# A change to a kernel

A Trainium2 kernel in Tile. Each change is traced through the code before it is run; then its result is given, and at the end why.

## The inputs

From the reference program:

~~~python
D_MODEL = 1024
BATCH = 1
SEQ = 2048
DEPTH = 1
MEM_LEN = 256
RMS_EPS = 1e-6
RW_HEADS = 8
RW_HEAD_DIM = 64
RW_WIDTH = RW_HEADS * RW_HEAD_DIM
DECAY_LORA = 64
AAA_LORA = 64
LNX_EPS = 64e-5
L2_EPS = 1e-12
SW_HEADS = 8
SW_KV_HEADS = 2
SW_GROUP = SW_HEADS // SW_KV_HEADS
SW_HEAD_DIM = 64
SW_WIDTH = SW_HEADS * SW_HEAD_DIM
SW_KV_WIDTH = SW_KV_HEADS * SW_HEAD_DIM
WINDOW = 128
BLOCK = 128
ROPE_THETA = 10000.0
NEG_INF = -1e30
X_HEADS = 4
X_HEAD_DIM = 128
X_WIDTH = X_HEADS * X_HEAD_DIM
N_BRANCHES = 3
IN_SPLITS = (RW_WIDTH, RW_WIDTH, RW_WIDTH, DECAY_LORA, AAA_LORA, RW_WIDTH,
             SW_WIDTH, SW_KV_WIDTH, SW_KV_WIDTH, SW_WIDTH,
             X_WIDTH, X_WIDTH,
             N_BRANCHES * D_MODEL)
IN_WIDTH = sum(IN_SPLITS)
kernel_name = 'hybrid_rwkv7_swa_sink_memxattn_gated'
~~~

The reference program's inputs, by name, type and shape:

~~~text
x: float32 [1, 2048, 1024]
mem: float32 [1, 256, 1024]
positions: int32 [1, 2048]
norm_g: float32 [1, 1024]
mem_norm_g: float32 [1, 1024]
w_in: float32 [1, 1024, 7552]
mu_rkv: float32 [1, 3, 512]
mu_wa: float32 [1, 2, 64]
w0: float32 [1, 512]
w2: float32 [1, 64, 512]
a0: float32 [1, 512]
a2: float32 [1, 64, 512]
k_k: float32 [1, 512]
k_a: float32 [1, 512]
r_k: float32 [1, 8, 64]
lnx_g: float32 [1, 512]
lnx_b: float32 [1, 512]
q_norm_g: float32 [1, 64]
k_norm_g: float32 [1, 64]
sinks: float32 [1, 8]
xq_norm_g: float32 [1, 128]
xk_norm_g: float32 [1, 128]
w_mem_kv: float32 [1, 1024, 1024]
w_proj_a: float32 [1, 512, 1024]
w_proj_b: float32 [1, 512, 1024]
w_proj_c: float32 [1, 512, 1024]
w_out: float32 [1, 1024, 1024]
~~~

## The kernel

This version passes the check below. Parts that the changes do not touch are left out, as marked.

~~~python
import math
from contextlib import ExitStack
import numpy as np
import concourse.bass as bass
import concourse.tile as tile
from concourse import mybir
F32 = mybir.dt.float32
F32R = mybir.dt.float32r
BF16 = mybir.dt.bfloat16
I32 = mybir.dt.int32
AF = mybir.ActivationFunctionType
ALU = mybir.AluOpType
AX = mybir.AxisListType
PSUM = bass.MemoryType.PSUM
T, D, M = 2048, 1024, 256
TB = 512
NG = 12
NRT = 6
SCRATCH = 1024
RAW = 3
C = 64
NC_ = TB // C
EPS = 1e-6
DEC = 0.5 * math.exp(-0.5)
PACE = [[[1.0] * 120, [1.42] * 120] for _ in range(2)]
B_R, B_K, B_V, B_WA, B_ZA, B_Q, B_SK, B_SV, B_ZB, B_XQ, B_ZC, B_G = 0, 4, 8, 12, 13, 17, 21, 22, 23, 27, 31, 35
PV = {}
_n = 0
for _name, _w in (("norm_g", 8), ("mem_norm_g", 8), ("mu_r", 4), ("mu_k", 4), ("mu_v", 4), ("mu_wa", 1),
                  ("w0", 4), ("a0", 4), ("k_k", 4), ("k_a", 4), ("r_k", 4), ("lnx_g", 4), ("lnx_b", 4),
                  ("q_g", 1), ("k_g", 1), ("xq_g", 1), ("xk_g", 1)):
    PV[_name] = (_n, _w)
    _n += _w
NPV = _n
LAT = {"PE": 200, "DVE": 45, "ACT": 35, "POOL": 80, "SP": 30}
NAMES = {mybir.EngineType.PE: "PE", mybir.EngineType.DVE: "DVE", mybir.EngineType.Activation: "ACT",
         mybir.EngineType.Pool: "POOL", mybir.EngineType.SP: "SP"}
class Step:
    def __init__(self, ins, masks):
        self.ins, self.eng = ins, NAMES[ins.engine]
        self.reads, self.writes = ([self.region(a.bass_ap, masks) for a in aps if getattr(a, "bass_ap", None) is not None]
                                   for aps in (ins.ins, ins.outs))
        self.reads, self.writes = ([r for r in l if r] for l in (self.reads, self.writes))
        self.before, self.after, self.opens, self.end = set(), [], [], None
        self.bytes = 512 * self.n((self.writes + self.reads)[0]) if self.is_dma() else 0
        getattr(self, "cost_" + ("SP" if self.bytes else self.eng))()
    def is_dma(self):
        return isinstance(self.ins, mybir.InstDMA)
    @staticmethod
    def region(ap, masks):
        t, dims = ap.tensor, tuple(tuple(d) for d in ap.ap)
        if not hasattr(t, "source_name"):
            return None
        if t._space != bass.MemoryType.SB:
            return t.name, 1, 1, dims, t._space == PSUM, ap.dtype
        row = math.prod(list(t.shape)[1:])
        key = dims, ap.offset, row
        if key not in masks:
            p, f = divmod(ap.offset, row)
            m = 1 << f
            for st, n in reversed(dims[1:]):
                if st:
                    m = sum(m << st * i for i in range(n)) if st * n < 4096 else -1
            masks[key] = sum(1 << q for q in range(p // 32, (p + dims[0][1] - 1) // 32 + 1)), m
        return (t.name, *masks[key], dims, False, ap.dtype)
    def n(self, r):
        return math.prod(d[1] for d in r[3][1:])
    def cost_PE(self):
        out, mov, w = self.writes[0], *self.reads[:2]
        n = self.n(out)
        self.tile = tuple(128 if r[3][0][1] > 64 else 64 if r[3][0][1] > 32 else 32 for r in (mov, out))
        self.dense = mov[5] == F32R
        if self.dense:
            self.busy = 14 + 0.424 * n
        elif self.ins.is_transpose:
            self.busy = 108 if self.tile[0] == 128 else 55
        elif self.tile[1] == 128:
            self.busy = 223 + max(0, n - 128) * 1.7 if self.tile[0] == 128 else 62 + max(0, n - 64) * 0.8
        else:
            self.busy = 32 if self.tile[1] == 32 else max(58, 0.86 * n)
        self.dur = max(270, self.busy + 160)
    def cost_ACT(self):
        r = self.reads[0]
        self.dur = (170 if r[4] else 206) + 0.83 * self.n(r) + 90 * (len(self.reads) - 1 + len(self.writes) - 1)
        self.busy = self.dur - 85
    def cost_DVE(self):
        r, two = self.reads[0] if self.reads else self.writes[0], sum(self.n(x) > 1 for x in self.reads) > 1
        slow = two or r[4] or type(self.ins).__name__ not in ("InstTensorScalarPtr", "InstTensorCopy", "InstMemset")
        self.dur = 155 + (1.05 if slow else 0.53) * self.n(r) + 30 * (len(self.reads) - 1)
        self.busy = max(60, self.dur - 85)
    def cost_POOL(self):
        n = self.n(self.writes[0])
        two = len(self.reads) > 1
        self.dur = (1300 if n > 256 else 900 if n > 64 else 450 + 150 * n) if two else 180 + 0.8 * n
        self.busy = self.dur + 80
    def cost_SP(self):
        self.dur, self.busy = 2200, 420
def steps(instructions, manual, ahead=1000):
    out, masks, seen, byname, opener = [], {}, {}, {}, {}
    for ins in instructions:
        if isinstance(ins, mybir.BassTilePoolBoundary):
            continue
        s = Step(ins, masks)
        for rs, w in ((s.reads, False), (s.writes, True)):
            for name, parts, words, _, psum, _ in rs:
                s.before |= {q for q, w2, p2, m2 in seen.get(name, ()) if (w or w2 or psum) and q is not s and p2 & parts and m2 & words}
        for name, parts, words, *_ in s.reads:
            seen.setdefault(name, []).append((s, False, parts, words))
        for name, parts, words, *_ in s.writes:
            old = seen.setdefault(name, [])
            old[:] = [x for x in old if x[0] is s or x[2] & ~parts or x[3] & ~words] + [(s, True, parts, words)]
        s.before |= {byname[x] for x in manual.get(ins.name, ())}
        s.before |= {opener.setdefault(r[0], s) for r in s.writes + s.reads} - {s}
        for b in s.before:
            b.after.append(s)
        byname[ins.name] = s
        s.rank = len(out)
        if any(r[0].startswith("whl") and (s.bytes or r[5] == F32R) for r in s.writes):
            s.rank = max(s.rank - ahead, min(s.rank, 15))
        if s.eng != "PE" and any(r[4] for r in s.reads):
            s.rank -= 600
        if s.eng == "DVE" and s.writes and s.writes[0][0].startswith(("ibc", "Yi")):
            s.rank += 500
        out.append(s)
    return out
class Tag:
    def __init__(self, bufs):
        self.free, self.queue = [None] * bufs, []
def lay_out(tc, todo):
    metas = {tag: meta.bufs for p in tc.info.pools if p.space != bass.MemoryType.DRAM for tag, meta in p.tag_meta.items()}
    source = {t.name: t.source_name for t in tc.info.tiles}
    tags = {tag: Tag(b) for tag, b in metas.items()}
    users, opened = {}, set()
    for s in todo:
        for name in {r[0] for r in s.reads + s.writes}:
            users.setdefault(name, []).append(s)
        for r in s.writes:
            if source[r[0]] in tags and r[0] not in opened:
                opened.add(r[0])
                s.opens.append(r[0])
                tags[source[r[0]]].queue.append(r[0])
    left = {name: len(u) for name, u in users.items()}
    heads = {tag: 0 for tag in tags}
    clock = {e: 0.0 for e in NAMES.values()}
    ready, parked = {e: {} for e in clock}, set()
    orders = {e: [] for e in clock}
    missing = {s: len(s.before) for s in todo}
    def seen_by(s, b):
        if b.eng == s.eng:
            return 0 if s.eng == "PE" else b.end + 30
        return b.end + LAT[s.eng]
    def room(s):
        at = 0.0
        for name in s.opens:
            t = tags[source[name]]
            if t.queue[heads[source[name]]] != name or not t.free:
                return None
            old = t.free[0]
            if old:
                at = max([at] + [seen_by(s, b) for b in last[old].values()])
        return at
    def offer(s):
        at = room(s)
        if at is None:
            parked.add(s)
            ready[s.eng].pop(s, None)
        else:
            parked.discard(s)
            ready[s.eng][s] = max([at] + [seen_by(s, b) for b in s.before])
    last = {name: {} for name in users}
    for s in todo:
        if not missing[s]:
            offer(s)
    tile, fp32, wires = (128, 128), False, 0
    for _ in todo:
        best = None
        for e, rs in ready.items():
            if rs:
                at = max(clock[e], min(rs.values()))
                if best is None or at < best[0]:
                    best = at, e
        at, e = best
        can = [s for s, t in ready[e].items() if t <= at]
        s = min(can, key=lambda s: s.rank)
        if e == "PE":
            if tile != (128, 128) and s.tile != tile:
                s = min(can, key=lambda s: (s.tile != tile, s.rank))
            if s.tile != tile:
                at += 95
            clock[e] = at + s.busy
            if s.dense and fp32:
                clock[e] += 95
            elif s.tile != tile and s.tile[1] < 128:
                clock[e] += 49
            tile, fp32 = s.tile, not s.dense
        else:
            clock[e] = at + s.busy
        s.end = at + s.dur
        if s.bytes:
            wires = s.end = max(wires, s.end) + s.bytes / 330
        del ready[e][s]
        orders[e].append(s)
        again = set()
        for name in s.opens:
            tag = source[name]
            tags[tag].free.pop(0)
            heads[tag] += 1
            again.add(tag)
        for name in {r[0] for r in s.reads + s.writes}:
            if e not in last[name] or last[name][e].end < s.end:
                last[name][e] = s
            left[name] -= 1
            if not left[name] and source[name] in tags:
                tags[source[name]].free.append(name)
                again.add(source[name])
        for a in s.after:
            missing[a] -= 1
            if not missing[a]:
                offer(a)
        if again:
            for a in [a for rs in (parked, *ready.values()) for a in rs if any(source[n] in again for n in a.opens)]:
                offer(a)
    return orders
def order(tc, manual):
    orders = lay_out(tc, steps(list(tc.nc.cur_bb.bb.instructions), manual))
    how = mybir.DependencyInfo(mybir.DependencyClass.NoSync, mybir.DependencyReason.DATA)
    for l in orders.values():
        for a, b in zip(l, l[1:]):
            tc.add_manual_dep(b.ins, a.ins.name, how, reason="order")
def build(tc, A, nsb=4):
    nc = tc.nc
    es = ExitStack()
    V, S, G, PE = nc.vector, nc.scalar, nc.gpsimd, nc.tensor
    def pool(name, bufs, **kw):
        return es.enter_context(tc.tile_pool(name=name, bufs=bufs, **kw))
    fp = pool("fp", 1)
    hp = pool("hp", 1)
    wp = pool("wp", 8)
    rp = pool("rp", 1)
    yp = pool("yp", 4)
    mp = pool("mp", 9)
    gp_ = pool("gp", NG)
    bp = pool("bp", 1)
    cp = pool("cp", 1)
    xp = pool("xp", 1)
    def g2(dt=F32, shape=(128, TB)):
        return gp_.tile(list(shape), dt, name="g2")
    ps = pool("ps", 1, space=PSUM)
    def mm_ps():
        return ps.tile([128, 512], F32, name="mm", bufs=2)
    def rw_ps():
        return ps.tile([128, 512], F32, name="rw", bufs=2)
    def s_ps():
        return ps.tile([128, 512], F32, name="as_", bufs=2)
    def o_ps():
        return ps.tile([128, 512], F32, name="oo", bufs=1)
    manual = {}
    def behind(later, earlier, done=False):
        manual.setdefault(later.ins.name, []).append(earlier.ins.name)
        tc.add_manual_dep(later.ins, earlier.ins.name, mybir.DependencyInfo(
            mybir.DependencyClass.Sync if done else mybir.DependencyClass.NoSync, mybir.DependencyReason.DATA), reason="order")
    def const(name, shape, src=None):
        t = (bp if name == "ident" else fp if name == "eye32" else cp).tile(shape, F32, name="c_" + name)
        nc.sync.dma_start(t, A[name] if src is None else src)
        return t
    mem0 = []
    for i in range(2):
        mem0.append([g2(), g2()])
        for u in range(2):
            nc.sync.dma_start(mem0[-1][u], A["mem"][i * 128:(i + 1) * 128, u * 512:(u + 1) * 512])
    ident = const("ident", [128, 128])
    pv = const("pv", [128, NPV])
    x0 = []
    for h in (0, 2):
        x0.append([])
        for i in (h, h + 1):
            x0[-1].append([])
            for u in range(2):
                xt = g2() if h else rp.tile([128, TB], F32, name="rt", bufs=NRT)
                nc.sync.dma_start(xt, A["x"][i * 128:(i + 1) * 128, u * 512:(u + 1) * 512])
                x0[-1][-1].append(xt)
    eye32 = const("eye32", [128, 32])
    bones = const("bones", [128, 2])
    ropec = const("ropec", [128, 2])
    nsink = const("sinks", [128, 8])
    gmask = cp.tile([128, 128], BF16, name="gmask")
    amask = bp.tile([128, 256], BF16, name="amask")
    def pcol(name, i=0):
        o, w = PV[name]
        return pv[:, o + i:o + i + 1]
    def pcols(name):
        o, w = PV[name]
        return pv[:, o:o + w]
    dv = fp.tile([128, 64], F32, name="dv")
    DV = {}
    def derive(name, w):
        o = sum(x[1] for x in DV.values())
        DV[name] = (o, w)
        return dv[:, o:o + w]
    def dcol(name, i=0):
        return dv[:, DV[name][0] + i:DV[name][0] + i + 1]
    for nm in ("mu_r", "mu_k", "mu_v", "mu_wa"):
        V.tensor_scalar(derive("o" + nm, PV[nm][1]), pcols(nm), -1.0, 1.0, op0=ALU.mult, op1=ALU.add)
    for nm in ("w0", "a0", "k_k", "k_a", "lnx_g", "lnx_b", "r_k"):
        V.tensor_scalar(derive("h" + nm, 4), pcols(nm), 0.5, None, op0=ALU.mult)
    V.tensor_scalar(derive("ohk_a", 4), pcols("k_a"), -0.5, 1.0, op0=ALU.mult, op1=ALU.add)
    V.tensor_tensor(derive("xg", 1), pcol("xq_g"), pcol("xk_g"), op=ALU.mult)
    V.tensor_scalar(nsink, nsink, -1.0, None, op0=ALU.mult)
    smask = bp.tile([128, TB], BF16, name="smask")
    G.memset(smask, 1.0)
    G.memset(smask.rearrange("p (c t) -> p c t", t=C)[:, :, 0], 0.0)
    mhalf = cp.tile([128, 32], F32, name="mhalf")
    G.memset(mhalf, -0.5)
    def rpow(out, in_, add, scale=1.0):
        if scale == 1.0:
            G.tensor_scalar(out, in_, add, None, op0=ALU.add)
        else:
            G.tensor_scalar(out, in_, scale, add, op0=ALU.mult, op1=ALU.add)
        n = out.shape[-1]
        G.tensor_tensor(out, out, mhalf[:, :n], op=ALU.pow)
    dp = pool("dp", 1, space=bass.MemoryType.DRAM)
    kept = {}
    def wblock(src, key=None):
        w = wp.tile([128, 2, 512], F32R, name="whl")
        if key in kept:
            nc.sync.dma_start(w.bitcast(F32), kept[key])
            return w[:, 0], w[:, 1]
        raw = wp.tile([128, 512], F32, name="raw", bufs=RAW)
        nc.sync.dma_start(raw, src)
        S.activation(w[:, 0], raw, AF.Copy)
        V.tensor_tensor(w[:, 1], raw, w[:, 0].bitcast(F32), op=ALU.subtract)
        if key is not None and nsb > 1:
            kept[key] = dp.tile([128, 2, 512], F32, name=f"k{len(kept)}")
            nc.sync.dma_start(kept[key], w.bitcast(F32))
        return w[:, 0], w[:, 1]
    def wtiles(src, k, key=None):
        for b in range(2):
            hi, lo = (t.rearrange("p (k c) -> p k c", k=k // 2) for t in wblock(src[:, b * 512:(b + 1) * 512], key and key + (b,)))
            for j in range(k // 2):
                yield hi[:, j], lo[:, j]
    def gemm3(out, pairs):
        n = len(pairs)
        for i, ((lh, ll), (rh, rl)) in enumerate(pairs):
            PE.matmul(out, lh, rh, start=i == 0, stop=False)
            PE.matmul(out, lh, rl, start=False, stop=False)
            PE.matmul(out, ll, rh, start=False, stop=i == n - 1)
    def norm_T(ntile, g, hi, lo, rows):
        ss = xp.tile([128, 4, 2], F32, name="ss", bufs=2)
        rs = xp.tile([128, 4], F32, name="rs", bufs=2)
        for h in range(0, ntile, 2):
            xs = rows[h // 2]
            for i, xt in zip((h, h + 1), xs):
                for u in range(2):
                    sq = rp.tile([128, 512], BF16, name="ibc", bufs=2)
                    if u:
                        V.tensor_tensor_reduce(sq, xt[u], xt[u], 1.0, 0.0, ALU.mult, ALU.add, ss[:, i, u:u + 1])
                    else:
                        S.activation(sq, xt[u], AF.Square, accum_out=ss[:, i, u:u + 1])
            V.tensor_tensor(rs[:, h:h + 2], ss[:, h:h + 2, 0], ss[:, h:h + 2, 1], op=ALU.add)
            rpow(rs[:, h:h + 2], rs[:, h:h + 2], EPS, 1.0 / D)
            for i, xt in zip((h, h + 1), xs):
                for u in range(2):
                    V.tensor_scalar(xt[u], xt[u], rs[:, i:i + 1], None, op0=ALU.mult)
            for k in range(0, 8, 2):
                pt = (s_ps if k % 4 else rw_ps)().rearrange("p (k t) -> p k t", k=2)
                for kk in range(2):
                    for i, xt in enumerate(xs):
                        PE.transpose(pt[:, kk, i * 128:(i + 1) * 128], xt[k // 4][:, (k + kk) % 4 * 128:(k + kk) % 4 * 128 + 128], ident)
                for kk in range(2):
                    o = slice(h * 128, (h + 2) * 128)
                    a, b = (t[(k + kk) // 2][:, (k + kk) % 2, o] if isinstance(t, list) else t[:, k + kk, o] for t in (hi, lo))
                    S.activation(a, pt[:, kk, :256], AF.Copy, scale=g[:, k + kk:k + kk + 1])
                    V.scalar_tensor_tensor(b, pt[:, kk, :256], g[:, k + kk:k + kk + 1], a.bitcast(F32), op0=ALU.mult, op1=ALU.subtract)
    def proj(blk, hT, n=TB):
        o = mm_ps()
        gemm3(o[:, :n], [(w, (hT[0][:, k, :n], hT[1][:, k, :n])) for k, w in enumerate(wtiles(A["w_in"][blk], 8, ("in", blk)))])
        return o
    def tok_stat(sq, nh, ntile, out):
        rhs = bones if nh == 2 else ones1
        for i in range(ntile):
            PE.matmul(out[:, i * nh:(i + 1) * nh], sq[:, i * 128:(i + 1) * 128], rhs, start=True, stop=True)
    ones2 = bp.tile([128, 128], F32R, name="ones2")
    S.activation(ones2.rearrange("p (a b) -> p a b", a=2), bones.unsqueeze(2).to_broadcast([128, 2, 64]), AF.Copy)
    ones1 = cp.tile([128, 1], F32, name="ones1")
    V.memset(ones1, 1.0)
    def bcast_T(out, st, nh, ntile):
        w = 128 // nh
        rep = tmp()[:, :ntile * 128]
        V.tensor_copy(rep.rearrange("p (a b) -> p a b", b=w), st[:, :ntile * nh].unsqueeze(2).to_broadcast([128, ntile * nh, w]))
        for i in range(ntile):
            PE.transpose(out[:, i * 128:(i + 1) * 128], rep[:, i * 128:(i + 1) * 128], ident)
    cosT = bp.tile([128, TB], F32, name="cosT")
    sinT = bp.tile([128, TB], F32, name="sinT")
    def rope_tables(b):
        TWO_PI = 2 * math.pi
# ... lines 396 to 402 left out
        if True:
            o = slice(b * TB, (b + 1) * TB)
            pi = g2(I32)
            nc.sync.dma_start(pi, A["positions"][:, o].to_broadcast([128, TB]))
            an = g2()
            V.tensor_copy(an, pi)
            V.tensor_scalar(an, an, ropec[:, 0:1], None, op0=ALU.mult)
            ni = g2(I32)
            V.tensor_scalar(ni, an, 1.0 / TWO_PI, None, op0=ALU.mult)
            nf = g2()
            V.tensor_copy(nf, ni)
            for c in parts:
                V.scalar_tensor_tensor(an, nf, -c, an, op0=ALU.mult, op1=ALU.add)
            nj = g2(I32)
            V.tensor_scalar(nj, an, 1.0 / TWO_PI, None, op0=ALU.mult)
            V.tensor_copy(nf, nj)
# ... lines 419 to 426 left out
    HALVES = [(i + 16) % 32 for i in range(32)]
    def rope(out, u):
        sh = g2()
        V.stream_shuffle(sh, u, HALVES)
        V.tensor_tensor(u, u, cosT, op=ALU.mult)
        V.tensor_tensor(sh, sh, sinT, op=ALU.mult)
        V.tensor_tensor(out, u, sh, op=ALU.add)
    Kd = [dp.tile([128, 2, M], F32, name=f"mk{h}") for h in range(4)]
    Vd = dp.tile([128, 2, 512], F32, name="mv")
    def hT_tiles():
        return (hp.tile([128, 8, TB], F32R, name="hH"), hp.tile([128, 8, TB], F32R, name="hL"))
    def mem_norm():
        m4 = [[mp.tile([128, 2, M], F32R, name="mB") for _ in range(4)] for _ in range(2)]
        norm_T(2, pcols("mem_norm_g"), *m4, [mem0])
        return [[t[k // 2][:, k % 2] for k in range(8)] for t in m4]
    def mem_kv(mT):
        kgs, sts = {}, {}
        def keys(h):
            o = mm_ps()[:, :M]
            gemm3(o, [(w, (mT[0][k], mT[1][k])) for k, w in enumerate(wtiles(A["w_mk"][h], 8))])
            sq = g2()[:, :M]
            S.activation(sq, o, AF.Square)
            kg = g2()[:, :M]
            S.activation(kg, o, AF.Copy, scale=dcol("xg"))
            kgs[h] = sq, kg
        def stats(h):
            st = s_ps()
            tok_stat(kgs[h][0], 1, 2, st)
            rs = xp.tile([128, 8], F32, name="st8", bufs=2)
            V.tensor_copy(rs[:, :2], st[:, :2])
            rpow(rs[:, :2], rs[:, :2], EPS, 1.0 / 128)
            sts[h] = rs
        def scaled(h):
            kg = kgs[h][1]
            bc = s_ps()
            bcast_T(bc, sts[h], 1, 2)
            V.tensor_tensor(kg, kg, bc[:, :M], op=ALU.mult)
            km = rp.tile([128, 2, M], F32R, name="km", bufs=2)
            S.activation(km[:, 0], kg, AF.Copy)
            V.tensor_tensor(km[:, 1], kg, km[:, 0].bitcast(F32), op=ALU.subtract)
            nc.sync.dma_start(Kd[h], km.bitcast(F32))
# ... lines 468 to 486 left out
        for i in range(2):
            t = g2()
            S.activation(t, o[i], AF.Copy)
            nc.sync.dma_start(Vd[:, i], t)
        yield 9.836
    carry = [cp.tile([128, 13], F32, name=f"carry{i}") for i in range(2)]
    G.memset(carry[0], 0.0)
    Sst = bp.tile([128, 4, 64], F32, name="Sst")
    G.memset(Sst, 0.0)
    Pt = cp.tile([128, NC_, 65], F32, name="Pt")
    G.memset(Pt, 1.0)
    def chunks(t):
        return t.rearrange("p (c t) -> p c t", t=C)
    def shift(o, blk, mu, omu, sb, tag, bufs=1):
        t = rp.tile([128, TB], F32, name=tag, bufs=bufs)
        S.activation(t, o, AF.Copy, scale=omu)
        V.scalar_tensor_tensor(t[:, 1:], o[:, :TB - 1], mu, t[:, 1:], op0=ALU.mult, op1=ALU.add)
        V.scalar_tensor_tensor(t[:, 0:1], carry[sb % 2][:, blk:blk + 1], mu, t[:, 0:1], op0=ALU.mult, op1=ALU.add)
        V.tensor_copy(carry[1 - sb % 2][:, blk:blk + 1], o[:, TB - 1:TB])
        return t
    def tmp(tag="rt", bufs=NRT):
        return rp.tile([128, TB], F32, name=tag, bufs=bufs)
    EV, OD = slice(0, 64), slice(64, 128)
    pend = []
    def rwkv_prep(p, i, Z, dk, Nc, sb, hT, lwla, group):
        def big(name):
            if not i:
                return rp.tile([128, NC_, 128], F32, name=name)
            t = wp.tile([128, NC_, 128], F32, name="whl")
            G.memset(t[:, 0, 0:1], 0.0)
            return t
        QE, QO, AB, BK = (big(n) for n in ("QE", "QO", "AB", "BK"))
# ... lines 519 to 536 left out
        Pl = xp.tile([128, NC_], F32, name="Pl", bufs=4)
# ... lines 538 to 598 left out
        rkh, rkl = (rp.tile([128, TB], F32R, name="rt", bufs=NRT) for _ in range(2))
# ... lines 600 to 603 left out
        yt = yp.tile([128, TB], F32, name="ya")
# ... lines 605 to 614 left out
    def rwkv_inverse(group, Z, Nc):
        n = len(group) * NC_
        halves = [(slice(b, b + 32), slice(b + 32, b + 64)) for b in (0, 64)]
        N_ = Nc.rearrange("p i c t -> p (i c) t")
        Y = rp.tile([128, n, 32], F32, name="Yi")
        V.tensor_copy(Y, eye32.unsqueeze(1).to_broadcast([128, n, 32]))
        for s in range(31):
            w = 31 - s
            bc = rp.tile([128, n, 32], F32, name="ibc", bufs=2)
# ... lines 624 to 627 left out
        X = rp.tile([128, n, 32], F32, name="ibc", bufs=2)
# ... lines 629 to 633 left out
        R = rp.tile([128, n, 32], F32, name="ibc", bufs=2)
# ... lines 635 to 652 left out
    def rwkv_chain(group, Z, dk, hT, yas):
        n = len(group)
        per = NC_ // n
        HH = [(i, e, h, g) for i, g in enumerate(group) for e, h in ((0, EV), (1, OD))]
        ycs = []
        def burst(ms, prev=None, after=()):
            for m in ms:
                for u in after:
                    behind(m, u, True)
                if prev:
                    behind(m, prev)
                after, prev = (), m
            return prev
        def yslot(i, c, e):
            return yps[OD if (c + e) % 2 else EV, i, c % per // 2, e]
        def from_u(c):
            return [PE.matmul(yslot(i, c, e), g[2][h, c, C:], Z[h, i, e, c], start=False, stop=i == n - 1 and c % per == per - 1) for i, e, h, g in HH]
        upds = []
        for c in range(NC_):
            if c % per == 0:
                yps = ps.tile([128, n, per // 2, 2, C], F32, name="yps", bufs=1)
# ... lines 674 to 676 left out
            W = rp.tile([128, n, C], F32, name="W", bufs=1)
            V.tensor_copy(W, pw)
            SP = rp.tile([128, n, C], F32, name="SP", bufs=1)
# ... lines 680 to 692 left out
            if c % per == per - 1:
                burst(from_u(c), prev, upds[:1])
                mean = xp.tile([128, 8], F32, name="st8", bufs=2)
# ... lines 696 to 702 left out
        for (p, _, _, _, _, yt), yc in zip(group, ycs):
            ysq = tmp()
            S.activation(ysq, yc, AF.Square)
            var = xp.tile([128, 8], F32, name="var", bufs=2)
# ... lines 707 to 724 left out
    def silu2(blk, hT):
        o = proj(blk, hT)
        t = g2()
        S.activation(t, o, AF.Tanh, scale=0.5)
        V.scalar_tensor_tensor(t, t, 1.0, o, op0=ALU.add, op1=ALU.mult)
        return t
    def split_y(y, yh, yl, br, j, sb):
        a = yp.tile([128, TB], F32R, name="yh")
        b = yp.tile([128, TB], F32R, name="yl")
        S.activation(a, y, AF.Copy)
        V.tensor_tensor(b, y, a.bitcast(F32), op=ALU.subtract)
        yh.append(a)
        yl.append(b)
    def cross_head(h, sb, hT, yh, yl):
        km = rp.tile([128, 2, M], F32R, name="km", bufs=2)
        nc.sync.dma_start(km.bitcast(F32), Kd[h])
        vm = rp.tile([128, 2, 128], F32, name="vm", bufs=2)
        nc.sync.dma_start(vm, Vd[:, :, h * 128:(h + 1) * 128])
        o = proj(B_XQ + h, hT)
        qh, ql = g2(F32R), g2(F32R)
        S.activation(qh, o, AF.Copy)
        V.tensor_tensor(ql, o, qh.bitcast(F32), op=ALU.subtract)
        sq = g2()
        S.activation(sq, o, AF.Square)
        yield 1.717
        st = s_ps()
        tok_stat(sq, 1, 4, st)
        rs = xp.tile([128, 8], F32, name="st8", bufs=2)
        V.tensor_copy(rs[:, :4], st[:, :4])
        rpow(rs[:, :4], rs[:, :4], 128 * EPS)
        mx = xp.tile([128, 8], F32, name="mx", bufs=2)
        sps = []
        for t2 in range(2):
            sp = s_ps().rearrange("p (a m) -> p a m", a=2)
            for i in range(2):
                tk = slice((2 * t2 + i) * 128, (2 * t2 + i + 1) * 128)
                gemm3(sp[:, i], [((qh[:, tk], ql[:, tk]), (km[:, 0], km[:, 1]))])
            V.tensor_reduce(mx[:, 2 * t2:2 * t2 + 2], sp, axis=AX.X, op=ALU.max)
            sps.append(sp)
        V.scalar_tensor_tensor(mx[:, :4], mx[:, :4], -1.0, rs[:, :4], op0=ALU.mult, op1=ALU.mult)
        prs = []
        for t2 in range(2):
            pr = g2(shape=(128, 2, M))
            for i in range(2):
                q = 2 * t2 + i
                S.activation(pr[:, i], sps[t2][:, i], AF.Exp, scale=rs[:, q:q + 1], bias=mx[:, q:q + 1],
                             accum_out=mx[:, 4 + q:5 + q])
            prs.append(pr)
        dn = xp.tile([128, 8], F32, name="dn", bufs=2)
        V.tensor_scalar(dn[:, :4], mx[:, 4:], 2.0, None, op0=ALU.mult)
        V.reciprocal(dn[:, :4], dn[:, :4])
        yield 5.667
        oo = o_ps()
        for t2 in range(2):
            pt = s_ps().rearrange("p (k i t) -> p k i t", k=2, i=2)
            for i in range(2):
                q = 2 * t2 + i
                V.tensor_scalar(prs[t2][:, i], prs[t2][:, i], dn[:, q:q + 1], None, op0=ALU.mult)
                for kt in range(2):
                    PE.transpose(pt[:, kt, i], prs[t2][:, i, kt * 128:(kt + 1) * 128], ident)
            pts = g2(shape=(128, 2, 256))
            S.activation(pts.rearrange("p k t -> p (k t)"), pt.rearrange("p k i t -> p (k i t)"), AF.Copy)
            for kt in range(2):
                PE.matmul(oo[:, t2 * 256:(t2 + 1) * 256], vm[:, kt], pts[:, kt], start=kt == 0, stop=kt == 1)
        yield 3
        z = silu2(B_ZC + h, hT)
        V.tensor_tensor(z, oo, z, op=ALU.mult)
        split_y(z, yh, yl, "c", h, sb)
        yield 6.427
    kH = bp.tile([128, 2, 128 + TB], F32R, name="KsH")
    kL = bp.tile([128, 2, 128 + TB], F32R, name="KsL")
    vt = bp.tile([128, 5, 128], F32, name="Vt")
    def swa_kv(sb, hT):
        o = slice(sb * TB, (sb + 1) * TB)
        if sb:
            G.tensor_copy(kH[:, :, :128], kH[:, :, TB:])
            G.tensor_copy(kL[:, :, :128], kL[:, :, TB:])
            G.tensor_copy(vt[:, 0], vt[:, 4])
        kp = proj(B_SK, hT)
        sq = g2()
        S.activation(sq, kp, AF.Square)
        kg = g2()
        S.activation(kg, kp, AF.Copy, scale=pcol("k_g"))
        st = s_ps()
        tok_stat(sq, 2, 4, st)
        rs = xp.tile([128, 8], F32, name="st8", bufs=2)
        V.tensor_copy(rs, st[:, :8])
        rpow(rs, rs, EPS, 1.0 / 64)
        yield 4.63
        bc = s_ps()
        bcast_T(bc, rs, 2, 4)
        V.tensor_tensor(kg, kg, bc, op=ALU.mult)
        rope(kg, kg)
        for g, h in enumerate((EV, OD)):
            for to in (h, EV if g else OD):
                S.activation(kH[to, g, 128:], kg[h], AF.Copy)
                V.tensor_tensor(kL[to, g, 128:], kg[h], kH[h, g, 128:].bitcast(F32), op=ALU.subtract)
        vp = proj(B_SV, hT)
        vs = g2()
        S.activation(vs, vp, AF.Copy)
        yield 6
        pt = s_ps()
        for i in range(4):
            PE.transpose(pt[:, i * 128:(i + 1) * 128], vs[:, i * 128:(i + 1) * 128], ident)
        S.activation(vt[:, 1:].rearrange("p a b -> p (a b)"), pt, AF.Copy)
    def swa_pair(j, sb, hT, yh, yl):
        o = slice(sb * TB, (sb + 1) * TB)
        qp = proj(B_Q + j, hT)
        sq = g2()
        S.activation(sq, qp, AF.Square)
        qg = g2()
        S.activation(qg, qp, AF.Copy, scale=pcol("q_g"))
        rope(qg, qg)
        qs = [g2(F32R), g2(F32R)]
        for q, h, l in zip(qs, (EV, OD), (OD, EV)):
            S.activation(q[h], qg[h], AF.Copy)
            V.tensor_tensor(q[l], qg[h], q[h].bitcast(F32), op=ALU.subtract)
        yield 5.067
        st = s_ps()
        tok_stat(sq, 2, 4, st)
        rs = xp.tile([128, 8], F32, name="st8", bufs=2)
        V.tensor_copy(rs, st[:, :8])
        rpow(rs, rs, 64 * EPS)
        g = j // 2
        mx = xp.tile([128, 4, 4], F32, name="mxs", bufs=2)
        prs = []
        m0s = [128 if sb == 0 and b == 0 else 0 for b in range(4)]
        for b0 in (0, 2):
            prs += [g2(shape=(128, 2, 256)) for _ in range(2)]
            sp = [s_ps().rearrange("p (b k) -> p b k", b=2) for _ in range(2)]
            for b in (b0, b0 + 1):
                m0 = m0s[b]
                for i in range(2):
                    for n, kk in enumerate((kH, kL)):
                        PE.matmul(sp[i][:, b - b0, m0:], qs[i][:, b * 128:(b + 1) * 128], kk[:, g, b * 128 + m0:b * 128 + 256], start=n == 0, stop=n == 1)
            for b in (b0, b0 + 1):
                m0 = m0s[b]
                for i in range(2):
                    V.tensor_tensor_reduce(prs[b][:, i, m0:], sp[i][:, b - b0, m0:], amask[:, m0:], 1.0, -3e38, ALU.add, ALU.max, mx[:, b, i:i + 1])
        yield 4.474
        r2 = rs.rearrange("p (b i) -> p b i", i=2)
        sk = nsink[:, 2 * j:2 * j + 2].unsqueeze(1).to_broadcast([128, 4, 2])
        V.scalar_tensor_tensor(mx[:, :, :2], mx[:, :, :2], -1.0, r2, op0=ALU.mult, op1=ALU.mult)
        V.tensor_tensor(mx[:, :, :2], mx[:, :, :2], sk, op=ALU.min)
        dn = xp.tile([128, 4, 2], F32, name="dns", bufs=2)
        V.tensor_tensor(dn, mx[:, :, :2], sk, op=ALU.subtract)
        S.activation(dn, dn, AF.Exp)
        for b in range(4):
            m0 = m0s[b]
            for i in range(2):
                S.activation(prs[b][:, i, m0:], prs[b][:, i, m0:], AF.Exp, scale=r2[:, b, i:i + 1], bias=mx[:, b, i:i + 1],
                             accum_out=mx[:, b, 2 + i:3 + i])
        V.tensor_tensor(dn, dn, mx[:, :, 2:], op=ALU.add)
        V.tensor_scalar(dn, dn, 2.0, None, op0=ALU.mult)
        V.reciprocal(dn, dn)
        yield 4
        Ps = []
        for b in range(4):
            m0 = m0s[b]
            kb0 = m0 // 128
            for i in range(2):
                V.tensor_scalar(prs[b][:, i, m0:], prs[b][:, i, m0:], dn[:, b, i:i + 1], None, op0=ALU.mult)
            pt = s_ps().rearrange("p (a k q) -> p a k q", a=2, k=2)
            for i in range(2):
                for kb in range(kb0, 2):
                    PE.transpose(pt[:, i, kb], prs[b][:, i, kb * 128:(kb + 1) * 128], ident)
            P_ = g2(shape=(128, 2, 2, 128))
            last = S.activation(P_[:, :, kb0:], pt[:, :, kb0:], AF.Copy)
            Ps.append(P_)
        ops_ = o_ps()
        prev = None
        for b in range(4):
            kb0 = m0s[b] // 128
            for kb in range(kb0, 2):
                for i, h in enumerate((EV, OD)):
                    m = PE.matmul(ops_[h, b * 128:(b + 1) * 128], vt[:, b + kb, g * 64:(g + 1) * 64], Ps[b][:, i, kb], start=kb == kb0, stop=kb == 1)
                    behind(m, prev or last, not prev)
                    prev = m
        yield 4
        z = silu2(B_ZB + j, hT)
        V.tensor_tensor(z, ops_, z, op=ALU.mult)
        split_y(z, yh, yl, "b", j, sb)
        yield 6
    def gate(i, o, hT):
        gp = proj(B_G + 8 * i + o, hT)
        t = g2()
        S.activation(t, gp, AF.Tanh, scale=0.5)
        return t
    def merge(i, yh, yl, accs, hT, first=False, orange=range(8), gates=None):
        for o in orange:
            yield 3.718
            w = [t.rearrange("p (k c) -> p k c", k=4) for t in wblock(A["w_proj"][i, o], ("proj", i, o))]
            g = gates[o] if gates else gate(i, o, hT)
            pp = mm_ps()
            gemm3(pp, [((w[0][:, k], w[1][:, k]), (yh[k], yl[k])) for k in range(4)])
            if first:
                acc = mp.tile([128, TB], F32, name="mB")
                V.scalar_tensor_tensor(acc, g, 1.0, pp, op0=ALU.add, op1=ALU.mult)
                accs.append(acc)
            else:
                V.scalar_tensor_tensor(g, g, 1.0, pp, op0=ALU.add, op1=ALU.mult)
                V.tensor_tensor(accs[o], accs[o], g, op=ALU.add)
    def output(sb, accs):
        mh, ml = [], []
        for o in range(8):
            a = g2(F32R)
            S.activation(a, accs[o], AF.Copy)
            b = mp.tile([128, TB], F32R, name="mB")
            V.tensor_tensor(b, accs[o], a.bitcast(F32), op=ALU.subtract)
            mh.append(a)
            ml.append(b)
        for n in range(2):
            op = [mm_ps(), s_ps(), mm_ps(), s_ps()]
            for k in range(8):
                wh, wl = wblock(A["w_out"][n, k], ("out", n, k))
                for tt in range(4):
                    tk = slice(tt * 128, (tt + 1) * 128)
                    PE.matmul(op[tt], mh[k][:, tk], wh, start=k == 0, stop=False)
                    PE.matmul(op[tt], mh[k][:, tk], wl, start=False, stop=False)
                    PE.matmul(op[tt], ml[k][:, tk], wh, start=False, stop=k == 7)
            for tt in range(4):
                rows = slice(sb * TB + tt * 128, sb * TB + (tt + 1) * 128)
                xr = g2()
                nc.scalar.dma_start(xr, A["x"][rows, n * 512:(n + 1) * 512])
                V.scalar_tensor_tensor(xr, op[tt], 0.5, xr, op0=ALU.mult, op1=ALU.add)
                nc.scalar.dma_start(A["out"][rows, n * 512:(n + 1) * 512], xr)
    def masks():
        for t, n in ((gmask, "gmask"), (amask, "amask")):
            full = g2()[:, :t.shape[1]]
            nc.sync.dma_start(full, A[n])
            G.tensor_copy(t, full)
    def x_norm(sb):
        t = hT_tiles()
        norm_T(4, pcols("norm_g"), *t, x0)
        return t
    def x_scales(sb):
        ss = xp.tile([128, 4, 2], F32, name="ss", bufs=2)
        for i in range(4):
            for u in range(2):
                xr = tmp()
                nc.scalar.dma_start(xr, A["x"][sb * TB + i * 128:sb * TB + (i + 1) * 128, u * 512:(u + 1) * 512])
                sq = rp.tile([128, 512], BF16, name="ibc", bufs=2)
                S.activation(sq, xr, AF.Square, accum_out=ss[:, i, u:u + 1])
        rs = xp.tile([128, 4], F32, name="rs", bufs=2)
        V.tensor_tensor(rs, ss[:, :, 0], ss[:, :, 1], op=ALU.add)
        rpow(rs, rs, EPS, 1.0 / D)
        bc = s_ps()
        bcast_T(bc, rs, 1, 4)
        rb = tmp()
        S.activation(rb, bc, AF.Copy)
        return rb
    def x_cols(sb, rb):
        hi, lo = hT_tiles()
        for k in range(8):
            xt = tmp()
            nc.scalar.dma_start(xt, A["xt"][k * 128:(k + 1) * 128, sb * TB:(sb + 1) * TB])
            V.tensor_tensor(xt, xt, rb, op=ALU.mult)
            g = pcol("norm_g", k)
            S.activation(hi[:, k], xt, AF.Copy, scale=g)
            V.scalar_tensor_tensor(lo[:, k], xt, g, hi[:, k].bitcast(F32), op0=ALU.mult, op1=ALU.subtract)
        return hi, lo
    mT = mem_norm()
    hT = x_norm(0)
    masks()
    for _ in mem_kv(mT):
        pass
    for sb in range(nsb):
        wa = proj(B_WA, hT)
        low = shift(wa, B_WA, pcol("mu_wa"), dcol("omu_wa"), sb, "rr_")
        S.activation(low[EV], low[EV], AF.Tanh)
        lwla = [rp.tile([128, TB], F32R, name=f"lwla{i}") for i in range(2)]
        for t, h, o in zip(lwla, (EV, OD), (OD, EV)):
            S.activation(t[h], low[h], AF.Copy)
            V.tensor_tensor(t[o], low[h], t[h].bitcast(F32), op=ALU.subtract)
        yas = []
        ya, yb, yc_ = ([], []), ([], []), ([], [])
        accs = []
        def stream_r():
            n = 2
            for p0 in range(0, 4, n):
                group, Z = [], rp.tile([128, 2, 2, NC_, C], F32, name="Z")
                dk = xp.tile([128, 2, NC_], F32, name="dk", bufs=2)
                Nc = rp.tile([128, 2, NC_, 32], F32, name="Nc")
                for p in range(p0, p0 + n):
                    yield from rwkv_prep(p, p - p0, Z, dk, Nc, sb, hT, lwla, group)
                yield from rwkv_inverse(group, Z, Nc)
                yield from rwkv_chain(group, Z, dk, hT, yas)
            while pend:
                pend.pop(0)()
            yield 0.412
        def stream_f():
            for h in range(4):
                yield from cross_head(h, sb, hT, *yc_)
            rope_tables(sb)
            yield from swa_kv(sb, hT)
            yield 6.938
            for j in range(4):
                yield from weave(swa_pair(j, sb, hT, *yb), merge(2, *yc_, accs, hT, first=True, orange=(2 * j, 2 * j + 1)))
            yield from merge(1, *yb, accs, hT)
            for o in range(8):
                gates.append(gate(0, o, hT))
                yield 5.908
        gates = []
        for _ in weave(*(paced(g, PACE[min(sb, 1)][i]) for i, g in enumerate((stream_r(), stream_f())))):
            pass
        for p in range(4):
            split_y(yas[p], *ya, "a", p, sb)
        rb = x_scales(sb + 1) if sb + 1 < nsb else None
        for _ in merge(0, *ya, accs, hT, gates=gates):
            pass
        if rb is not None:
            hT = x_cols(sb + 1, rb)
        output(sb, accs)
    order(tc, manual)
    es.close()
def paced(g, paces):
    for f, d in zip(paces, g):
        yield f * d
def weave(*gens):
    live = [[0.0, i, g] for i, g in enumerate(gens)]
    now = 0.0
    while live:
        live.sort(key=lambda x: x[:2])
        e = live[0]
        try:
            d = next(e[2])
        except StopIteration:
            live.pop(0)
            continue
        e[0] += d
        t = min(x[0] for x in live)
        if t > now:
            yield t - now
            now = t
def perm64():
    return np.concatenate([np.r_[0:16], np.r_[32:48], np.r_[16:32], np.r_[48:64]])
def host(inputs):
    f = np.float32
    g = {k: np.asarray(v)[0] if k not in ("x", "mem", "positions") else np.asarray(v) for k, v in inputs.items()}
    pm = perm64()
    w = g["w_in"]
    cols = np.arange(w.shape[1])
    for base, n in ((2176, 8), (2688, 2)):
        cols[base:base + 64 * n] = (base + 64 * np.arange(n)[:, None] + pm[None, :]).ravel()
    w = w[:, cols]
    A = {}
    A["w_in"] = w.reshape(8, 128, 59, 128).transpose(2, 1, 0, 3).reshape(59, 128, 1024)
    A["w_proj"] = np.stack([g["w_proj_" + b].reshape(4, 128, 8, 128).transpose(2, 1, 0, 3).reshape(8, 128, 512) for b in "abc"])
    A["w_out"] = g["w_out"].reshape(8, 128, 2, 512).transpose(2, 0, 1, 3)
    A["w_mk"] = g["w_mem_kv"][:, :512].reshape(8, 128, 4, 128).transpose(2, 1, 0, 3).reshape(4, 128, 1024)
    A["w_mv"] = g["w_mem_kv"][:, 512:].reshape(8, 128, 512)
# ... lines 1076 to 1079 left out
    pvs = {"norm_g": g["norm_g"], "mem_norm_g": g["mem_norm_g"], "mu_r": g["mu_rkv"][0], "mu_k": g["mu_rkv"][1],
           "mu_v": g["mu_rkv"][2], "mu_wa": g["mu_wa"].reshape(-1), "w0": g["w0"], "a0": g["a0"], "k_k": g["k_k"],
           "k_a": g["k_a"], "r_k": g["r_k"].reshape(-1), "lnx_g": g["lnx_g"], "lnx_b": g["lnx_b"],
           "q_g": np.tile(g["q_norm_g"][pm], 2), "k_g": np.tile(g["k_norm_g"][pm], 2),
# ... lines 1084 to 1099 left out
INV = (10000.0 ** (-np.arange(32) / 32)).astype(np.float32)
def kernel(**inputs):
# ... lines 1102 to 1105 left out
    for n, a in host(inputs).items():
        arrays["in_" + n] = a
        A[n] = nc.dram_tensor("in_" + n, a.shape, mybir.dt.from_np(a.dtype), kind="ExternalInput").ap()
    A["out"] = nc.dram_tensor("out_0", (T, D), F32, kind="ExternalOutput").ap()
# ... lines 1110 to 1114 left out
~~~

## The check

Each version is built for the chip and then run in the instruction-level simulator with its race detector on. The run must end, and the outputs must be finite and agree with the reference within bounds. A version can fail by a data race, a semaphore race, a deadlock, NaN or inf, wrong values, a read of memory that it has not written, or a refusal by the build. The simulator fills memory that was never written with NaN and refuses most reads of bytes that still belong to an earlier tile. Tile gives a tile its slot at its first write; tiles of one tag take their slots in the order in which the code first writes them, while other ready work may be reordered; a deadlock over slots is found when the kernel is built.

## Change 1, to the kernel above

~~~diff
--- before.py
+++ after.py
@@ -32,6 +32,7 @@
     PV[_name] = (_n, _w)
     _n += _w
 NPV = _n
+LOOSE = {"g2", "rt"}
 LAT = {"PE": 200, "DVE": 45, "ACT": 35, "POOL": 80, "SP": 30}
 NAMES = {mybir.EngineType.PE: "PE", mybir.EngineType.DVE: "DVE", mybir.EngineType.Activation: "ACT",
          mybir.EngineType.Pool: "POOL", mybir.EngineType.SP: "SP"}
@@ -140,7 +141,6 @@
                 s.opens.append(r[0])
                 tags[source[r[0]]].queue.append(r[0])
     left = {name: len(u) for name, u in users.items()}
-    heads = {tag: 0 for tag in tags}
     clock = {e: 0.0 for e in NAMES.values()}
     ready, parked = {e: {} for e in clock}, set()
     orders = {e: [] for e in clock}
@@ -153,7 +153,7 @@
         at = 0.0
         for name in s.opens:
             t = tags[source[name]]
-            if t.queue[heads[source[name]]] != name or not t.free:
+            if name not in t.queue[:len(t.free) if source[name] in LOOSE else bool(t.free)]:
                 return None
             old = t.free[0]
             if old:
@@ -204,7 +204,7 @@
         for name in s.opens:
             tag = source[name]
             tags[tag].free.pop(0)
-            heads[tag] += 1
+            tags[tag].queue.remove(name)
             again.add(tag)
         for name in {r[0] for r in s.reads + s.writes}:
             if e not in last[name] or last[name][e].end < s.end:
~~~

### Trace

1. The hunks in order.
 - Hunk 1 adds `LOOSE = {"g2", "rt"}`: SBUF tags with `NG = 12` and `NRT = 6` slots.
 - Hunk 2 drops `heads`, the per-tag index of the next tile to open.
 - Hunk 3 changes the test in `room(s)`. It was "is the queue's head and a slot is free"; now the name must be in `t.queue[:len(t.free)]` for g2 and rt, or `t.queue[:1]` or `[:0]` (through `bool(t.free)`) for other tags.
 - Hunk 4 replaces `heads[tag] += 1` by `queue.remove(name)`.
 - No engine instruction, operand, shape, PSUM bank or space total changes. Only the lists returned by `lay_out` can change.

2. Tags outside LOOSE. The slice length is `True` or `False`, which works as 1 or 0. With removal on open, `queue[:1]` is the old `queue[heads]`. mm, rw, as_, oo, whl, raw, mB and the rest keep their first-write order. This closes on `tags[tag].queue.remove(name)`.

3. Can the Python model run dry, so that `at, e = best` unpacks None? For a loose tag with f free slots, index i opens only if i < f. Afterwards f-1 slots are free and the i earlier names sit at 0..i-1, with i <= f-1. Each earlier tile still has a slot. Example: f=4, i=3 leaves 3 slots for 3 earlier names. The model is not blocked by this overtaking alone.

4. Stale entries in `ready`: an open can shrink `free` and push a name out of the window. `again.add(tag)` runs at the open, and the following loop re-offers parked and ready steps of that tag; `offer` parks one that no longer fits. The name taken is still queued at its own `remove`, since each tile is opened by one step. Closed.

5. What happens with the lists? `order` chains each neighbouring pair: `tc.add_manual_dep(b.ins, a.ins.name, how, reason="order")`. On each engine, b cannot be placed before a. This is a hard edge. Tile, however, takes first writes of one tag in code order. The old head test produced lists that respected that; the new test need not. Question: does a list ever open a later tile of g2 or rt before an earlier one on the same engine?

6. Initial loads: mem0 takes 4 g2, the second half of x0 takes 4, and the two mask loads follow. All are on SP, whose choice is the lowest rank among ready steps, so these appear in code order. No inversion here.

7. End of a superblock. `gates` holds 8 g2 tiles. `merge(0, ..., gates=gates)` opens no g2 and frees `gates[o]` after the add into `accs[o]`. Next in code order `output` opens `a = g2(F32R)` eight times on ACT, each needing its `accs[o]`. Then come `xr = g2()` tiles, whose first write is `nc.scalar.dma_start(xr, A["x"][...])`. That DMA is also in the ACT list, because `self.eng` is `NAMES[ins.engine]`.

8. Dependences of the xr load: its source is an input DRAM tensor, for which `region` returns None when it lacks `source_name`; its output is a fresh g2. So `s.before` is empty of data, and `missing` is 0 from the start. Only `room` held it back.

9. A middle trip by hand: suppose accs 0..4 are done, a0..a4 open, and gates 5..7 live. Live g2 = 5 + 3 = 8, so free = 4. The queue is a5, a6, a7, xr0. xr0 has index 3 < 4, so it is offered. a5 still waits for `accs[5]`, which needs 12 projection matmuls and two DVE instructions. The choice takes `can = [s for s, t in ready[e].items() if t <= at]` at the earliest possible time, so an ACT with no other ready work takes xr0 before a5. The rank does not protect a5, because it is not ready. Before the change, index 3 was refused.

10. The resulting edges: the chain puts a5's activation after xr0's DMA on ACT. Tag order puts xr0's first write after a5's. The two edges form a cycle, over slots, at scheduling.

11. Could ACT stay occupied through every such window? Its remaining work in merge 0 is the `wblock` casts if the weight is not kept, and for sb > 0 the kept path skips them with a DMA on SP. Idle gaps on ACT are thus expected. `x_scales` gives the same pattern on rt: its `xr = tmp()` loads are on `nc.scalar`, without data predecessors, and can pass rt tiles of `rwkv_chain` first written by ACT. Some of those lines are left out. In four superblocks, one inversion suffices.

12. Other faults: semaphores come from Tile's own dependence tracking and from the Sync edges of `behind(..., True)`, and the edges that `order` adds are NoSync, so a changed order removes none of these dependences. Values do not change either. The forecast is that the scheduler in the build meets an ACT list demanding a later g2 or rt tile before an earlier one and finds no instruction it may place. A pass would need Tile to tolerate first writes out of code order, or no inversion in any list.

Verdict before the run: it deadlocks (chance of passing: 14 in 100).

### Result

The version deadlocked.

~~~text
DeadlockException: Deadlock detected!
  line 1110, in kernel: with tile.TileContext(nc) as tc:
~~~

## Trying a fix

Step 10 found it: the `DeadlockException` at line 1110, leaving `TileContext`, fits lists against code order in `g2` or `rt`. Inversions across engines can cycle too, so the repair must issue strict first writes everywhere; the loose plan supplies only priorities for a second, strict pass.

~~~diff
--- before.py
+++ after.py
@@ -128,9 +128,11 @@
     def __init__(self, bufs):
         self.free, self.queue = [None] * bufs, []
-def lay_out(tc, todo):
+def lay_out(tc, todo, loose=()):
     metas = {tag: meta.bufs for p in tc.info.pools if p.space != bass.MemoryType.DRAM for tag, meta in p.tag_meta.items()}
     source = {t.name: t.source_name for t in tc.info.tiles}
     tags = {tag: Tag(b) for tag, b in metas.items()}
     users, opened = {}, set()
+    for s in todo:
+        s.opens = []
     for s in todo:
         for name in {r[0] for r in s.reads + s.writes}:
@@ -154,5 +156,5 @@
         for name in s.opens:
             t = tags[source[name]]
-            if name not in t.queue[:len(t.free) if source[name] in LOOSE else bool(t.free)]:
+            if name not in t.queue[:len(t.free) if source[name] in loose else bool(t.free)]:
                 return None
             old = t.free[0]
@@ -196,5 +198,5 @@
         else:
             clock[e] = at + s.busy
-        s.end = at + s.dur
+        s.at, s.end = at, at + s.dur
         if s.bytes:
             wires = s.end = max(wires, s.end) + s.bytes / 330
@@ -223,5 +225,9 @@
     return orders
 def order(tc, manual):
-    orders = lay_out(tc, steps(list(tc.nc.cur_bb.bb.instructions), manual))
+    todo = steps(list(tc.nc.cur_bb.bb.instructions), manual)
+    lay_out(tc, todo, LOOSE)
+    for rank, s in enumerate(sorted(todo, key=lambda s: s.at)):
+        s.rank = rank
+    orders = lay_out(tc, todo)
     how = mybir.DependencyInfo(mybir.DependencyClass.NoSync, mybir.DependencyReason.DATA)
     for l in orders.values():
~~~

The second pass opens only the head of each tag, so its lists, the data edges and the code order of first writes share one valid sequence. Resetting `opens` prevents duplicate entries from the first pass. The new ranks could make the strict model run dry across tags, or expose an ordering that the model lacks; since the strict test already passed with heavily shifted ranks, a pass is likely. Chance of passing: 83 in 100.

The patched version passed the check.

The run confirms that strict lists from the new ranks build and pass; the patched version was not run on a chip. The patch cures the fault. It gives up overtaking in the issued lists, and in the second pass the loose plan's start times replace the hand-set ranks, which still steer the first pass. "must issue strict first writes everywhere" is too strong: an inversion across engines cycles only if the earlier write waits on something behind the later. Putting the head test back in `room` would also have removed the inversions, but it would have undone the change.

## Why change 1 failed

The rule comes from the check's text: tiles of one tag are first written in code order. `order` turns each neighbouring pair on an engine into `tc.add_manual_dep(b.ins, a.ins.name, ...)`, so the lists that it receives have to agree with that order. Before the change, `t.queue[heads[source[name]]] != name` let only the head of a tag open, which protected these lines.

On a chip. The build stops while the instructions are being ordered, so no program exists and nothing reaches a chip.

The trace in hindsight. Steps 5, 9 and 10 decided it, and they hold: hard neighbour edges, an opening out of turn, then the clash with first-write order. Step 9's count, with 4 slots free and xr0 at index 3, is right, but the state itself was assumed and not run.

Step 4 is wrong that an open can "push a name out of the window". With f free slots and an open at index i < f, names ahead of it lie at f-2 or lower and names behind it move down by one, so all the others in the window still fit in f-1. The slip does not touch the verdict.

Step 11's "Idle gaps on ACT are thus expected" was a guess about the modelled clock. Its list of ACT's remaining work was also too short: the modelled ACT list also holds the `x_scales` and `x_cols` loads and activations where a next superblock exists, and the `w_out` casts of `output` where they are not kept. Any of these that is ready can fill a gap. Its rt part leaned in part on left-out lines of `rwkv_chain`; of the first writes by ACT that it needs there, `S.activation(ysq, yc, AF.Square)` is printed.

The runs do not settle whether xr0 and a5, an rt pair or a pair on two engines closed the cycle. Step 5 asked only about one engine; the patched version keeps strict order in the whole modelled schedule and so covers both kinds. The runs showed no second fault.

To carry over. When a hand-written ordering model feeds hard dependence edges to Tile, check that any relaxed slot rule still yields lists that agree with the order in which the code first writes the tiles of each tag. A free slot for every overtaken tile keeps the model running but does not make its order acceptable to Tile. A relaxed plan can still set priorities for a strict pass.
